# A change to a kernel

A Trainium2 kernel in Tile for eight cores. Each change is traced through the code before it is run; then its result is given, and at the end why.

## The inputs

From the reference program:

~~~python
D_MODEL = 1024
BATCH = 1
SEQ = 2048
DEPTH = 1
CHUNK = 64
Q_BLOCK = 2 * CHUNK
CONV_WIDTH = 31
D_CONV = D_MODEL // 2
SB_HEADS = 8
SB_HEAD_DIM = 64
D_SB = SB_HEADS * SB_HEAD_DIM
EPS = 1e-6
IN_SIZES = (2 * D_CONV, D_CONV, D_SB, D_SB, D_SB, D_SB, D_MODEL, D_MODEL)
D_IN = sum(IN_SIZES)
IN_SPLITS = tuple(int(i) for i in np.cumsum(IN_SIZES)[:-1])
kernel_name = "hybrid_conformer_conv_stickbreaking_gated"
_drawn_inputs = setup_float32
def setup_float32(seed: int = 0) -> dict:
    key = jax.random.key(0)
    ks = jax.random.split(key, 16)
    f32 = jnp.float32
    x = jax.random.normal(ks[0], (BATCH, SEQ, D_MODEL), f32)
    c = jax.random.normal(ks[1], (BATCH, D_MODEL), f32)
    w_ada = jax.random.normal(ks[2], (DEPTH, D_MODEL, 3 * D_MODEL), f32) * (0.1 * D_MODEL ** -0.5)
    b_small = 0.02 * jax.random.normal(ks[3], (DEPTH, 3 * D_MODEL), f32)
    b_ada = b_small + jnp.concatenate(
        [jnp.zeros((DEPTH, 2 * D_MODEL), f32), jnp.ones((DEPTH, D_MODEL), f32)], axis=-1)
    norm_g = 1.0 + 0.02 * jax.random.normal(ks[4], (DEPTH, D_MODEL), f32)
    w_in = jax.random.normal(ks[5], (DEPTH, D_MODEL, D_IN), f32) * D_MODEL ** -0.5
    q_gain = 1.0 + 0.02 * jax.random.normal(ks[6], (DEPTH, SB_HEAD_DIM), f32)
    k_gain = 1.0 + 0.02 * jax.random.normal(ks[7], (DEPTH, SB_HEAD_DIM), f32)
    w_dw = jax.random.normal(ks[8], (DEPTH, CONV_WIDTH, D_CONV), f32) * CONV_WIDTH ** -0.5
    b_dw = 0.02 * jax.random.normal(ks[9], (DEPTH, D_CONV), f32)
    ln_g = 1.0 + 0.02 * jax.random.normal(ks[10], (DEPTH, D_CONV), f32)
    ln_b = 0.02 * jax.random.normal(ks[11], (DEPTH, D_CONV), f32)
    w_conv_out = jax.random.normal(ks[12], (DEPTH, D_CONV, D_MODEL), f32) * D_CONV ** -0.5
    w_sb_out = jax.random.normal(ks[13], (DEPTH, D_SB, D_MODEL), f32) * D_SB ** -0.5
    w_out = jax.random.normal(ks[14], (DEPTH, D_MODEL, D_MODEL), f32) * D_MODEL ** -0.5
    return {"x": x, "c": c, "w_ada": w_ada, "b_ada": b_ada, "norm_g": norm_g, "w_in": w_in,
            "q_gain": q_gain, "k_gain": k_gain, "w_dw": w_dw, "b_dw": b_dw, "ln_g": ln_g,
            "ln_b": ln_b, "w_conv_out": w_conv_out, "w_sb_out": w_sb_out, "w_out": w_out}
def setup_float32(seed=0):
    import zlib
    import numpy as np
    out = dict(_drawn_inputs(seed))
    spreads = {}
    factors = {'norm_g': 6.537, 'q_gain': 8.0, 'k_gain': 8.0, 'b_dw': 7.866, 'ln_g': 8.0, 'ln_b': 8.0}
    for name, (base, spread) in spreads.items():
        noise = np.random.default_rng([zlib.crc32(name.encode()), seed]).standard_normal(out[name].shape)
        drawn = base * np.exp(spread * noise) if base else spread * noise
        out[name] = __import__('jax').numpy.asarray(drawn.astype(out[name].dtype))
    for name, factor in factors.items():
        out[name] = (out[name] * factor).astype(out[name].dtype)
    return out
def setup_inputs():
    return {k: jnp.asarray(v).astype(jnp.bfloat16) for k, v in setup_float32(0).items()}
~~~

## The kernel

This version passes the check below.

~~~python
import numpy as np
import ml_dtypes
from contextlib import ExitStack
import concourse.bass as bass
import concourse.tile as tile
from concourse import mybir
from concourse.replica_groups import get_cc_xor_peer_info
BF = mybir.dt.bfloat16
F32 = mybir.dt.float32
ACTF = mybir.ActivationFunctionType
ALU = mybir.AluOpType
AX = mybir.AxisListType
EPS = 1e-6
NC = 8
GROUPS = [list(range(NC))]
def input_shard_spec():
    cores = ("core_a", "core_b", "hbm")
    return {
        "w_ada": (None, None, cores),
        "b_ada": (None, cores),
    }
def _consts():
    eye = np.eye(128, dtype=np.float32)
    rev = eye[::-1].copy()
    a = np.arange(128)
    mask = np.where(a[None, :] > a[:, None], 0.0, -30000.0).astype(np.float32)
    ones = np.full((128, 128), 1.0 / 512, np.float32)
    return np.concatenate([eye, rev, mask, ones], axis=1).astype(ml_dtypes.bfloat16)
def kernel(tc, ins, outs):
    nc = tc.nc
    with ExitStack() as es:
        es.enter_context(tc.manual_schedule())
        _body(tc, nc, es, ins, outs[0])
def _body(tc, nc, es, ins, out):
    PE, ACT, DVE, POOL, SP = nc.tensor, nc.scalar, nc.vector, nc.gpsimd, nc.sync
    x32 = ins["x"][0].rearrange("(n h) d -> n h d", h=32)
    x128 = ins["x"][0].rearrange("(n h) d -> n h d", h=128)
    w_in = ins["w_in"][0].rearrange("(k p) n -> p k n", p=128)
    consts = nc.inline_tensor(_consts(), name="kconsts")
    eyef = nc.inline_tensor(np.eye(24, dtype=np.float32), name="keyef")
    flags = np.ones((NC, 128, 1), np.float32)
    flags[0] = 0.0
    flagt = nc.inline_tensor(flags, name="kflags")
    pw = es.enter_context(tc.sbuf_pool(name="pw", bufs=1))
    mm = es.enter_context(tc.psum_pool(name="mm", bufs=2))
    pa = es.enter_context(tc.sbuf_pool(name="pa", bufs=1))
    early = tc.sbuf_pool(name="early", bufs=1)
    pe_ = early.__enter__()
    p1 = tc.psum_pool(name="p1", bufs=1)
    pp = p1.__enter__()
    def load(dst, src, n=512):
        for c in range(0, src.shape[-1], n):
            SP.dma_start(out=dst[:, c : c + n], in_=src[:, c : c + n])
    cc = pe_.tile([128, 8], BF, name="cc")
    ACT.dma_start(out=cc[:], in_=ins["c"][0].rearrange("(p k) -> p k", k=8))
    wada = pe_.tile([128, 8, 384], BF, name="wada")
    wa = ins["w_ada"][0].rearrange("(p k) n -> p k n", k=8)
    for h in range(2):
        ACT.dma_start(out=wada[:, 4 * h : 4 * h + 4, :], in_=wa[:, 4 * h : 4 * h + 4, :])
    bada = pe_.tile([1, 384], BF, name="bada")
    POOL.dma_start(out=bada[:], in_=ins["b_ada"][:, :])
    kc = pw.tile([128, 512], BF, name="kc")
    POOL.dma_start(out=kc[:], in_=consts[:, :])
    eye = kc[:, 0:128]
    rev = kc[:, 128:256]
    maskb = kc[:, 256:384]
    on512 = kc[:, 384:512]
    ng = pe_.tile([8, 128], BF, name="ng")
    POOL.dma_start(out=ng[:], in_=ins["norm_g"][0].rearrange("(a b) -> a b", b=128))
    ef = pw.tile([24, 24], F32, name="ef")
    POOL.dma_start(out=ef[:], in_=eyef[:, :])
    wdwr = pe_.tile([31, 512], BF, name="wdwr")
    POOL.dma_start(out=wdwr[:], in_=ins["w_dw"][0])
    rows = pe_.tile([14, 128], BF, name="rows")
    POOL.dma_start(out=rows[12:13, 0:64], in_=ins["q_gain"][:, :])
    POOL.dma_start(out=rows[13:14, 0:64], in_=ins["k_gain"][:, :])
    pid = SP.partition_id()
    xt = pw.tile([128, 2, 1024], BF, name="xt")
    SP.dma_start(out=xt[:, 0, :], in_=x128[bass.ds(pid, 1), :, :].rearrange("a p d -> (a p) d"))
    SP.dma_start(out=xt[:, 1, :], in_=x128[bass.ds(pid + 8, 1), :, :].rearrange("a p d -> (a p) d"))
    wqkv = pw.tile([128, 8, 1536], BF, name="wqkv", tag="slotm")
    for k in range(2):
        load(wqkv[:, k, 0:1024], w_in[:, k, 1536:2560])
    epst = pw.tile([128, 1], F32, name="epst")
    DVE.memset(epst[:], EPS)
    zero = pw.tile([128, 1], F32, name="zero")
    DVE.memset(zero[:], 0.0)
    idle = pw.tile([128, 128], BF, name="idle")
    DVE.memset(idle[:], 0.0)
    def keep_warm(n):
        ps = mm.tile([128, 512], F32, name="warm_ps", tag="mm")
        for i in range(n):
            PE.matmul(ps[:], lhsT=idle[:], rhs=idle[:].unsqueeze(1).broadcast_to([128, 4, 128]), start=i == 0, stop=i == n - 1)
    keep_warm(6)
    ss = pe_.tile([128, 3], F32, name="ss")
    DVE.memset(ss[:], 1024.0)
    csg = pe_.tile([128, 8], F32, name="csg")
    ACT.activation(csg[:], cc[:], ACTF.Sigmoid)
    warm = pe_.tile([128, 1], F32, name="warm")
    ACT.activation(warm[:], epst[:], ACTF.Sqrt)
    cact = pe_.tile([128, 8], BF, name="cact")
    DVE.tensor_mul(cact[:], csg[:], cc[:])
    mod_ps = mm.tile([1, 384], F32, name="mod_ps", tag="mm")
    for k in range(8):
        PE.matmul(mod_ps[:], lhsT=cact[:, k : k + 1], rhs=wada[:, k, :], start=k == 0, stop=k == 7)
    modr = pe_.tile([1, 384], F32, name="modr")
    DVE.tensor_add(modr[:], mod_ps[:], bada[:])
    keep_warm(5)
    mod24 = pw.tile([24, 128], F32, name="mod24")
    with tc.collective(replica_groups=GROUPS, shared_outs=[mod24[:]], sems=1) as col:
        (sem,) = col.sems
        inc = col.remote_dma_broadcast_einops(
            mod24[:],
            modr[:].rearrange("o (j e) -> o j e", e=128),
            remote_sem=sem,
            repeat="R o j e -> S (R j o) e",
        )
        col.wait_inc(sem, inc, acquire=[mod24[:]])
    DVE.tensor_copy(wqkv[0:1, 2:8, 0:1].rearrange("p k o -> p (k o)"), modr[0:1, 0:6])
    for k in range(2, 8):
        load(wqkv[:, k, 0:1024], w_in[:, k, 1536:2560])
    xh = pe_.tile([64, 1024], BF, name="xh")
    SP.dma_start(
        out=xh[0:32, :], in_=x32[bass.ds((pid * 4 + 63) % 64, 1), :, :].rearrange("a p d -> (a p) d")
    )
    SP.dma_start(out=xh[32:64, :], in_=x32[bass.ds(pid * 4 + 31, 1), :, :].rearrange("a p d -> (a p) d"))
    flag = pw.tile([128, 1], F32, name="flag")
    SP.dma_start(out=flag[:], in_=flagt[bass.ds(pid, 1), :, :].rearrange("a p d -> (a p) d"))
    for k in range(8):
        load(wqkv[:, k, 1024:1536], w_in[:, k, 2560:3072])
    wglu = pw.tile([128, 8, 1024], BF, name="wglu", tag="slotg")
    for k in range(8):
        load(wglu[:, k, :], w_in[:, k, 0:1024])
    wgab = pw.tile([128, 8, 1024], BF, name="wgab", tag="sloth")
    wga = wgab[:, :, 0:512]
    wgb = wgab[:, :, 512:1024]
    for k in range(8):
        load(wga[:, k, :], w_in[:, k, 1024:1536])
    for k in range(8):
        load(wgb[:, k, :], w_in[:, k, 3072:3584])
    POOL.dma_start(out=rows[12:13, 64:128], in_=ins["q_gain"][:, :])
    POOL.dma_start(out=rows[13:14, 64:128], in_=ins["k_gain"][:, :])
    POOL.dma_start(out=rows[0:4, :], in_=ins["b_dw"][0].rearrange("(a b) -> a b", b=128))
    POOL.dma_start(out=rows[4:8, :], in_=ins["ln_g"][0].rearrange("(a b) -> a b", b=128))
    POOL.dma_start(out=rows[8:12, :], in_=ins["ln_b"][0].rearrange("(a b) -> a b", b=128))
    sq = pe_.tile([128, 1024], BF, name="sq")
    rs0 = pe_.tile([128, 3], F32, name="rs0")
    rs = pe_.tile([128, 3], F32, name="rs")
    dhi = pe_.tile([128, 3, 128], BF, name="dhi")
    dlo = pe_.tile([128, 3, 128], BF, name="dlo")
    def scale_diag(a):
        ACT.activation(rs0[:, a : a + 1], ss[:, a : a + 1], ACTF.Sqrt, scale=1.0 / 1024, bias=epst[:])
        DVE.reciprocal(rs[:, a : a + 1], rs0[:, a : a + 1])
        DVE.tensor_scalar(dhi[:, a, :], eye, rs[:, a : a + 1], None, op0=ALU.mult)
        DVE.scalar_tensor_tensor(dlo[:, a, :], eye, rs[:, a : a + 1], dhi[:, a, :], op0=ALU.mult, op1=ALU.subtract)
    sq2 = pe_.tile([128, 1024], BF, name="sq2")
    ACT.activation(sq[:], xt[:, 0, :], ACTF.Square, accum_out=ss[:, 0:1])
    DVE.scalar_tensor_tensor(
        sq2[:], xt[:, 1, :], 1.0, xt[:, 1, :], op0=ALU.mult, op1=ALU.mult, accum_out=ss[:, 1:2]
    )
    scale_diag(0)
    scale_diag(1)
    gps = mm.tile([128, 8], BF, name="gps", tag="mm")
    PE.transpose(gps[:], ng[:], eye[0:8, 0:8])
    ngc = pw.tile([128, 8], F32, name="ngc")
    DVE.tensor_copy(ngc[:], gps[:])
    hT = pw.tile([128, 8, 320], BF, name="hT")
    xps = [pp.tile([128, 2, 256], F32, name="xp", tag="x", bufs=4) for _ in range(4)]
    for q in range(4):
        for i in range(2):
            j = 2 * q + i
            for a in range(2):
                o_ = xps[q][:, i, 128 * a : 128 * a + 128]
                lw = xt[:, a, 128 * j : 128 * j + 128]
                PE.matmul(o_, lhsT=lw, rhs=dhi[:, a, :], start=True, stop=False)
                PE.matmul(o_, lhsT=lw, rhs=dlo[:, a, :], start=False, stop=True)
    keep_warm(3)
    mps = mm.tile([128, 24], F32, name="mps", tag="mm")
    PE.transpose(mps[:], mod24[:], ef[:])
    gs = pw.tile([128, 8], F32, name="gs")
    shf = pw.tile([128, 8], F32, name="shf")
    DVE.scalar_tensor_tensor(gs[:], mps[:, 8:16], 1.0, ngc[:], op0=ALU.add, op1=ALU.mult)
    DVE.tensor_copy(shf[:], mps[:, 0:8])
    def modulate(eng, o_, i_, j):
        if eng is DVE:
            DVE.tensor_scalar(o_, i_, gs[:, j : j + 1], shf[:, j : j + 1], op0=ALU.mult, op1=ALU.add)
        else:
            ACT.activation(o_, i_, ACTF.Identity, bias=shf[:, j : j + 1], scale=gs[:, j : j + 1])
    for j in range(8):
        modulate(
            (DVE, ACT)[j % 2],
            hT[:, j, :].rearrange("p (a c) -> p a c", a=2)[:, :, 32:160],
            xps[j // 2][:, j % 2, :].rearrange("p (a c) -> p a c", a=2),
            j,
        )
    def hrev(j):
        return hT[:, j, :].rearrange("p (a c) -> p a c", a=2)[:, :, 159:31:-1]
    def hone(j, a):
        return hT[:, j, 160 * a + 32 : 160 * a + 160]
    def hfwd(j):
        return hT[:, j, :].rearrange("p (a c) -> p a c", a=2)[:, :, 32:160]
    cols = pw.tile([128, 14], F32, name="cols")
    gain = pw.tile([128, 1], F32, name="gain")
    wdwT = pw.tile([128, 4, 31], F32, name="wdwT")
    wdwB = pw.tile([128, 4, 31], BF, name="wdwB")
    diags = {}
    def small_columns():
        rps = mm.tile([128, 14], BF, name="rps", tag="mm")
        PE.transpose(rps[:], rows[:], eye[0:14, 0:14])
        dps = mm.tile([128, 4, 32], BF, name="dps", tag="mm")
        for t in range(4):
            PE.transpose(dps[:, t, 0:31], wdwr[:, 128 * t : 128 * t + 128], eye[0:31, 0:31])
        DVE.tensor_copy(cols[:], rps[:])
        DVE.tensor_scalar(gain[:], cols[:, 12:13], cols[:, 13:14], 0.125, op0=ALU.mult, op1=ALU.mult)
        DVE.tensor_copy(wdwT[:], dps[:, :, 0:31])
        DVE.tensor_copy(wdwB[:], dps[:, :, 0:31])
    def build_diag(t, eng, n=31):
        d = pa.tile([128, 31, 128], BF, name="diag", tag="diag", bufs=2)
        diags[t] = d
        eng.tensor_mul(
            d[:, 0:n, :],
            eye.unsqueeze(1).broadcast_to([128, n, 128]),
            wdwB[:, t, 0:n].unsqueeze(2).broadcast_to([128, n, 128]),
        )
    snd = pe_.tile([64, 8, 4, 128], BF, name="snd")
    sndv = pe_.tile([64, 8, 2, 128], BF, name="sndv")
    rcv = pw.tile([128, 8, 4, 128], BF, name="rcv")
    DVE.memset(rcv[64:128], 0.0)
    rcvv = pw.tile([64, 8, 2, 128], BF, name="rcvv")
    def qk_mm(a, i):
        qk = pp.tile([128, 512], F32, name="qk", tag="x", bufs=4)
        for k in range(8):
            PE.matmul(qk[:], lhsT=hone(k, a), rhs=wqkv[:, k, 512 * i : 512 * i + 512], start=k == 0, stop=k == 7)
        sqk = pe_.tile([128, 512], F32, name="sqk", tag="sqk", bufs=2)
        ACT.activation(sqk[:], qk[:], ACTF.Square)
        s8 = pe_.tile([128, 8], F32, name="s8", tag="s8", bufs=2)
        DVE.tensor_reduce(s8[:], sqk[:].rearrange("p (h d) -> p h d", d=64), axis=AX.X, op=ALU.add)
        r8 = pe_.tile([128, 8], F32, name="r8", tag="r8", bufs=2)
        ACT.activation(r8[:], s8[:], ACTF.Sqrt, scale=1.0 / 64, bias=epst[:])
        i8 = pe_.tile([128, 8], F32, name="i8", tag="i8", bufs=2)
        DVE.reciprocal(i8[:], r8[:])
        qn = pe_.tile([128, 8, 64], BF, name="qn", tag="qn", bufs=3)
        DVE.tensor_mul(
            qn[:], qk[:].rearrange("p (h d) -> p h d", d=64), i8[:].unsqueeze(2).broadcast_to([128, 8, 64])
        )
        return qn
    def qk_tr(a, i, qn):
        tq = pp.tile([128, 4, 128], BF, name="tq", tag="t", bufs=2)
        for hp in range(4):
            PE.transpose(tq[:, hp, :], qn[:, 2 * hp : 2 * hp + 2, :].rearrange("p h d -> p (h d)"), rev)
        sv = snd[:, :, 2 * i + a, :].rearrange("p (m b) t -> p m b t", b=2)
        if i == 0:
            DVE.tensor_scalar(sv[:, :, 0, :], tq[0:64], gain[0:64, :], None, op0=ALU.mult)
            ACT.activation(sv[:, :, 1, :], tq[64:128], ACTF.Copy, scale=gain[64:128, :])
        else:
            DVE.tensor_copy(sv[:, :, 0, :], tq[0:64])
            ACT.copy(sv[:, :, 1, :], tq[64:128])
    vp = {}
    def v_half(hp, i):
        if i == 0:
            vp[hp] = mm.tile([128, 2, 256], F32, name="vps", tag="mm")
        vps = vp[hp]
        m = 2 * hp + i
        for k in range(8):
            PE.matmul(
                vps[:, i, :],
                lhsT=wqkv[:, k, 1024 + 128 * m : 1152 + 128 * m],
                rhs=hrev(k),
                start=k == 0,
                stop=k == 7,
            )
        if i == 1:
            sv = sndv[:, 4 * hp : 4 * hp + 4, :, :].rearrange("p (m a) c t -> p m a (c t)", a=2)
            DVE.tensor_copy(sv[:, :, 0, :], vps[0:64])
            ACT.copy(sv[:, :, 1, :], vps[64:128])
    def v_mm(hp):
        v_half(hp, 0)
        v_half(hp, 1)
    q0 = qk_mm(0, 0)
    small_columns()
    build_diag(0, POOL)
    build_diag(1, POOL)
    q1 = qk_mm(0, 1)
    q2 = qk_mm(1, 0)
    qk_tr(0, 0, q0)
    q3 = qk_mm(1, 1)
    qk_tr(0, 1, q1)
    v_mm(0)
    qk_tr(1, 0, q2)
    v_half(1, 0)
    qk_tr(1, 1, q3)
    ACT.activation(sq[0:64, :], xh[:], ACTF.Square, accum_out=ss[0:64, 2:3])
    scale_diag(2)
    v_half(1, 1)
    f2 = "p r c t -> p r (c t)"
    with tc.collective(replica_groups=GROUPS, shared_outs=[rcv[0:64], rcvv[:]], sems=2) as col:
        for d_, s_, sem in ((rcv[0:64], snd[:], col.sems[0]), (rcvv[:], sndv[:], col.sems[1])):
            inc = col.remote_dma_broadcast_einops(
                d_.rearrange(f2), s_.rearrange(f2), remote_sem=sem, rearrange="R p S f -> S p R f"
            )
            col.wait_inc(sem, inc, acquire=[d_])
    wm = pw.tile([128, 8, 2048], BF, name="wm", tag="slotm")
    for c in range(4):
        for k in range(8):
            load(wm[:, k, 512 * c : 512 * c + 512], w_in[:, k, 3584 + 512 * c : 4096 + 512 * c])
    wco = pw.tile([128, 4, 1024], BF, name="wco")
    for k in range(4):
        load(wco[:, k, :], ins["w_conv_out"][0, 128 * k : 128 * k + 128, :])
    wsb = pw.tile([128, 4, 1024], BF, name="wsb")
    for k in range(4):
        load(wsb[:, k, :], ins["w_sb_out"][0, 128 * k : 128 * k + 128, :])
    hps = pp.tile([128, 8, 64], F32, name="hps", tag="x", bufs=4)
    for j in range(8):
        lw = xh[:, 128 * j : 128 * j + 128]
        PE.matmul(hps[:, j, :], lhsT=lw, rhs=dhi[0:64, 2, 0:64], start=True, stop=False)
        PE.matmul(hps[:, j, :], lhsT=lw, rhs=dlo[0:64, 2, 0:64], start=False, stop=True)
    for j in range(8):
        halo_o = hT[:, j, :].rearrange("p (a c) -> p a c", a=2)[:, :, 0:32]
        modulate((DVE, ACT)[j % 2], halo_o, hps[:, j, :].rearrange("p (a c) -> p a c", a=2), j)
    p1.__exit__(None, None, None)
    early.__exit__(None, None, None)
    pl = es.enter_context(tc.sbuf_pool(name="pl", bufs=1))
    mm2 = es.enter_context(tc.psum_pool(name="mm2", bufs=1))
    zp = es.enter_context(tc.psum_pool(name="zp", bufs=2))
    tpp = es.enter_context(tc.psum_pool(name="tpp", bufs=2))
    op_ = es.enter_context(tc.psum_pool(name="op", bufs=1))
    turn = [0]
    def bank(shape, name):
        turn[0] = (turn[0] + 1) % 3
        if turn[0] == 2:
            return mm2.tile(shape, F32, name=name, tag="mm2")
        return mm.tile(shape, F32, name=name, tag="mm")
    u = pw.tile([128, 4, 320], BF, name="u")
    ga = pw.tile([128, 4, 256], BF, name="ga")
    gb = pw.tile([64, 8, 256], BF, name="gb")
    sm = pw.tile([128, 16, 256], BF, name="sm")
    yam = sm[:, 0:8, :]
    vsb = pa.tile([128, 16, 64], BF, name="vsb")
    def glu(t):
        b_ps = bank([128, 320], "b_ps")
        for k in range(8):
            PE.matmul(b_ps[:], lhsT=wglu[:, k, 512 + 128 * t : 640 + 128 * t], rhs=hT[:, k, :], start=k == 0, stop=k == 7)
            yield 320
        sg = pw.tile([128, 320], F32, name="sg", tag="sg", bufs=1)
        ACT.activation(sg[:], b_ps[:], ACTF.Sigmoid)
        a_ps = bank([128, 320], "a_ps")
        for k in range(8):
            PE.matmul(a_ps[:], lhsT=wglu[:, k, 128 * t : 128 * t + 128], rhs=hT[:, k, :], start=k == 0, stop=k == 7)
            yield 320
        DVE.tensor_mul(u[:, t, :], a_ps[:], sg[:])
        DVE.tensor_scalar(u[:, t, 0:32], u[:, t, 0:32], flag[:], None, op0=ALU.mult)
    def proj256(ps, w, c0):
        for k in range(8):
            PE.matmul(ps, lhsT=w[:, k, c0 : c0 + 128], rhs=hfwd(k), start=k == 0, stop=k == 7)
            yield 256
    def gate(w, hp):
        g_ps = bank([128, 2, 256], "g_ps")
        for i in range(2):
            yield from proj256(g_ps[:, i, :], w, 256 * hp + 128 * i)
        sg = pw.tile([128, 2, 256], F32, name="sgg", tag="sgg", bufs=1)
        ACT.activation(sg[:], g_ps[:], ACTF.Sigmoid)
        return g_ps, sg
    def gate_a(hp):
        g_ps, sg = yield from gate(wga, hp)
        DVE.tensor_mul(ga[:, 2 * hp : 2 * hp + 2, :], g_ps[:], sg[:])
    def gate_b(hp):
        g_ps, sg = yield from gate(wgb, hp)
        gv = gb[:, 4 * hp : 4 * hp + 4, :].rearrange("p (m a) t -> p m a t", a=2)
        DVE.tensor_mul(gv[:, :, 0, :], g_ps[0:64], sg[0:64])
        DVE.tensor_mul(gv[:, :, 1, :], g_ps[64:128], sg[64:128])
    def mgate(hp):
        m_ps = bank([128, 2, 256], "m_ps")
        for i in range(2):
            yield from proj256(m_ps[:, i, :], wm, 256 * hp + 128 * i)
        ACT.activation(sm[:, 2 * hp : 2 * hp + 2, :], m_ps[:], ACTF.Sigmoid)
    uc = pl.tile([128, 4, 256], F32, name="uc")
    ucb = pl.tile([128, 4, 256], BF, name="ucb")
    def conv(t, n=31):
        c_ps = bank([128, 2, 128], "c_ps")
        uv = u[:, t, :].rearrange("p (a c) -> p a c", a=2)
        for j in range(n):
            PE.matmul(c_ps[:], lhsT=diags[t][:, j, :], rhs=uv[:, :, j + 2 : j + 130], start=j == 0, stop=j == n - 1)
            yield 256
        cv = c_ps[:].rearrange("p a c -> p (a c)")
        ACT.activation(uc[:, t, :], cv, ACTF.Identity, bias=cols[:, t : t + 1])
        if n == 31:
            ACT.activation(ucb[:, t, :], cv, ACTF.Identity, bias=cols[:, t : t + 1])
    def conv_dve(t, j0):
        uv = u[:, t, :].rearrange("p (a c) -> p a c", a=2)
        ucv = uc[:, t, :].rearrange("p (a c) -> p a c", a=2)
        for j in range(j0, 31):
            src = uv[:, :, j + 2 : j + 130]
            if j == 0:
                DVE.tensor_scalar(ucv, src, wdwT[:, t, 0:1], cols[:, t : t + 1], op0=ALU.mult, op1=ALU.add)
            else:
                DVE.scalar_tensor_tensor(ucv, src, wdwT[:, t, j : j + 1], ucv, op0=ALU.mult, op1=ALU.add)
            yield
    def conv_round():
        for t in (2, 3):
            ACT.activation(ucb[:, t, :], uc[:, t, :], ACTF.Copy)
        yield 0
    u3 = pl.tile([128, 4, 256], BF, name="u3")
    xsq = pl.tile([128, 4, 256], BF, name="xsq")
    r0 = pl.tile([128, 256], F32, name="r0")
    r1 = pl.tile([128, 256], F32, name="r1")
    def ln_mean():
        mean = bank([128, 256], "mean")
        for t in range(4):
            PE.matmul(mean[:], lhsT=on512, rhs=ucb[:, t, :], start=t == 0, stop=t == 3)
            yield 256
        for t in range(4):
            DVE.tensor_sub(uc[:, t, :], uc[:, t, :], mean[:])
            ACT.activation(xsq[:, t, :], uc[:, t, :], ACTF.Square)
    def ln_var():
        var = bank([128, 256], "var")
        for t in range(4):
            PE.matmul(var[:], lhsT=on512, rhs=xsq[:, t, :], start=t == 0, stop=t == 3)
            yield 256
        ACT.activation(r0[:], var[:], ACTF.Sqrt, bias=epst[:])
        DVE.reciprocal(r1[:], r0[:])
    def ln_out(t):
        DVE.tensor_mul(uc[:, t, :], uc[:, t, :], r1[:])
        sl = pl.tile([128, 256], F32, name="sl", tag="sl", bufs=2)
        ACT.activation(sl[:], uc[:, t, :], ACTF.Sigmoid, scale=cols[:, 4 + t : 5 + t], bias=cols[:, 8 + t : 9 + t])
        DVE.tensor_scalar(
            uc[:, t, :], uc[:, t, :], cols[:, 4 + t : 5 + t], cols[:, 8 + t : 9 + t], op0=ALU.mult, op1=ALU.add
        )
        POOL.tensor_mul(sl[:], sl[:], ga[:, t, :])
        DVE.tensor_mul(u3[:, t, :], uc[:, t, :], sl[:])
        yield 0
    def ya(cp):
        y_ps = bank([128, 2, 256], "y_ps")
        for i in range(2):
            c0 = 256 * cp + 128 * i
            for k in range(4):
                PE.matmul(y_ps[:, i, :], lhsT=wco[:, k, c0 : c0 + 128], rhs=u3[:, k, :], start=k == 0, stop=k == 3)
                yield 256
        DVE.tensor_mul(yam[:, 2 * cp : 2 * cp + 2, :], y_ps[:], sm[:, 2 * cp : 2 * cp + 2, :])
    wo_ = {}
    def load_wo():
        wo = pw.tile([128, 8, 1024], BF, name="wo", tag="slotg")
        wo_[0] = wo
        for k in range(8):
            load(wo[:, k, :], ins["w_out"][0, 128 * k : 128 * k + 128, :])
    gbc = pl.tile([128, 1024], F32, name="gbc")
    def gate_bc():
        for q in range(2):
            g_ps = bank([128, 512], "gb_ps")
            for i in range(4):
                j = 16 + 4 * q + i
                PE.matmul(
                    g_ps[:, 128 * i : 128 * i + 128],
                    lhsT=ef[0:24, j : j + 1].broadcast_to([24, 128]),
                    rhs=mod24[:],
                    start=True,
                    stop=True,
                )
                yield 128
            ACT.copy(gbc[:, 512 * q : 512 * q + 512], g_ps[:])
    def gate_wout(k0, k1):
        for k in range(k0, k1):
            POOL.tensor_mul(wo_[0][:, k, :], wo_[0][:, k, :], gbc[:])
    def kcol(t):
        return rcv[:, t % 8, 2 + t // 8, :]
    def vtrans():
        v_ps = tpp.tile([128, 16, 64], BF, name="v_ps", tag="tp")
        for t in range(16):
            PE.transpose(v_ps[:, t, :], rcvv[:, t % 8, t // 8, :], eye[0:64, 0:64])
        ACT.copy(vsb[:], v_ps[:])
    ostile = pl.tile([64, 2, 8, 128], BF, name="ostile")
    sw = {}
    def keys(t0, n):
        r = t0 % 8
        v = rcv[:, :, 2 + t0 // 8, :]
        return v[:, r : (r - n if r >= n else None) : -1, :]
    def score_chunk(T, c):
        nb = T + 1
        if c == 0:
            s = pa.tile([128, 2049], F32, name="s", tag="s", bufs=2)
            w = pa.tile([128, 2048], BF, name="w", tag="w", bufs=2)
            sw[T] = (s, w)
            POOL.memset(s[:, 0:1], 1.0)
        s, w = sw[T]
        qv = rcv[:, T % 8, T // 8, :]
        n = min(4, nb - c)
        z = zp.tile([128, 4, 128], F32, name="z", tag="z")
        b = 0
        if c == 0:
            PE.matmul(z[:, 0, :], lhsT=eye, rhs=maskb, start=True, stop=False)
            PE.matmul(z[:, 0, :], lhsT=qv, rhs=kcol(T), start=False, stop=True)
            b = 1
        while b < n:
            t0 = T - (c + b)
            m = min(n - b, t0 % 8 + 1)
            PE.matmul(z[:, b : b + m, :], lhsT=qv, rhs=keys(t0, m), start=True, stop=True)
            b += m
        ACT.activation(
            s[:, 1 + 128 * c : 1 + 128 * (c + n)],
            z[:, 0:n, :].rearrange("p b k -> p (b k)"),
            ACTF.Sigmoid,
            scale=-1.0,
        )
    def stick(T, a, b):
        s, w = sw[T]
        init = 1.0 if a == 0 else s[:, a : a + 1]
        DVE.tensor_tensor_scan(
            s[:, 1 + a : 1 + b],
            s[:, 1 + a : 1 + b],
            zero[:].broadcast_to([128, b - a]),
            init,
            op0=ALU.mult,
            op1=ALU.max,
        )
        POOL.tensor_sub(w[:, a:b], s[:, a:b], s[:, 1 + a : 1 + b])
    def first_half(T):
        nb = T + 1
        for c in range(0, nb, 4):
            score_chunk(T, c)
            if c == 4 and nb > 8:
                stick(T, 0, 1024)
            if c + 4 >= nb:
                stick(T, 1024 if nb > 8 else 0, 128 * nb)
            yield
    def second_half(T):
        nb = T + 1
        s, w = sw[T]
        o_ps = op_.tile([128, 64], F32, name="o_ps", tag="o")
        chunks = list(range(0, nb, 8))
        wts = []
        for c in chunks:
            n = min(8, nb - c)
            tp = tpp.tile([128, 1024], BF, name="wt_ps", tag="tp")
            for i in range(n):
                PE.transpose(tp[:, 128 * i : 128 * i + 128], w[:, 128 * (c + i) : 128 * (c + i) + 128], eye)
            wt = pa.tile([128, 1024], BF, name="wt", tag="wt", bufs=2)
            ACT.copy(wt[:, 0 : 128 * n], tp[:, 0 : 128 * n])
            wts.append(wt)
            yield
        for c, wt in zip(chunks, wts):
            for i in range(min(8, nb - c)):
                b = c + i
                PE.matmul(
                    o_ps[:],
                    lhsT=wt[:, 128 * i : 128 * i + 128],
                    rhs=vsb[:, T - b, :],
                    start=b == 0,
                    stop=b == nb - 1,
                )
            if c != chunks[-1]:
                yield
        ob = pa.tile([128, 64], BF, name="ob", tag="ob", bufs=2)
        ACT.copy(ob[:], o_ps[:])
        yield
        ot = op_.tile([64, 128], BF, name="ot", tag="o")
        PE.transpose(ot[:], ob[:], rev)
        ACT.copy(ostile[:, T // 8, T % 8, :], ot[:])
        yield
    late = {}
    def open_late():
        t = pw.tile([128, 16384], BF, name="late", tag="slotm")
        t2 = pw.tile([128, 8192], BF, name="late2", tag="sloth")
        late["fall"] = [
            t2[:].rearrange("p (q r d) -> p q r d", q=2, r=8),
            t[:, 0:8192].rearrange("p (q r d) -> p q r d", q=2, r=8),
        ]
        late["fin"] = [t[:, 8192:9216], t[:, 9216:10240]]
        late["orecv"] = [t[0:64, 10240 + 1024 * i : 11264 + 1024 * i].rearrange("p (r d) -> p r d", r=8) for i in range(2)]
        late["yT"] = [t[:, 12288 + 1024 * i : 13312 + 1024 * i].rearrange("p (r d) -> p r d", r=8) for i in range(2)]
        late["og"] = [t[:, 14336 + 512 * i : 14848 + 512 * i].rearrange("p (r d) -> p r d", r=4) for i in range(2)]
        cm = tc.collective(
            replica_groups=GROUPS,
            shared_outs=[late["fall"][0], late["fall"][1], late["orecv"][0], late["orecv"][1]],
            sems=6,
        )
        late["cm"] = cm
        late["col"] = cm.__enter__()
    def send_o(a):
        col = late["col"]
        sem = col.sems[4 + a]
        inc = col.remote_dma_broadcast_einops(
            late["orecv"][a], ostile[:, a], remote_sem=sem, rearrange="R p S f -> S p R f"
        )
        col.wait_inc(sem, inc, acquire=[late["orecv"][a]])
    def final_y(a):
        ts_ = slice(128 * a, 128 * a + 128)
        og = late["og"][a]
        orv = late["orecv"][a].rearrange("p (m b) t -> p m b t", b=2)
        gv = gb[:].rearrange("p (m b) t -> p m b t", b=2)
        for b in range(2):
            DVE.tensor_mul(og[64 * b : 64 * b + 64], orv[:, :, b, :], gv[:, :, b, ts_])
        yT = late["yT"][a]
        for q in range(2):
            y_ps = bank([128, 4, 128], "yb_ps")
            for i in range(4):
                c0 = 512 * q + 128 * i
                for k in range(4):
                    PE.matmul(y_ps[:, i, :], lhsT=wsb[:, k, c0 : c0 + 128], rhs=og[:, k, :], start=k == 0, stop=k == 3)
                    yield 128
            tmp = pl.tile([128, 4, 128], F32, name="ytmp", tag="ytmp", bufs=2)
            DVE.tensor_mul(tmp[:], y_ps[:], sm[:, 8 + 4 * q : 12 + 4 * q, ts_])
            DVE.tensor_add(yT[:, 4 * q : 4 * q + 4, :], tmp[:], yam[:, 4 * q : 4 * q + 4, ts_])
    def final_out(a):
        yT = late["yT"][a]
        fin = late["fin"][a]
        wo = wo_[0]
        for q in range(2):
            f_ps = bank([128, 512], "f_ps")
            qs = slice(512 * q, 512 * q + 512)
            PE.matmul(f_ps[:], lhsT=eye, rhs=xt[:, a, qs], start=True, stop=False)
            yield 512
            for k in range(8):
                PE.matmul(f_ps[:], lhsT=yT[:, k, :], rhs=wo[:, k, qs], start=False, stop=k == 7)
                yield 512
            ACT.copy(fin[:, qs], f_ps[:])
    def gather():
        pieces = [(a, q) for a in (1, 0) for q in range(2)]
        fall = late["fall"]
        col = late["col"]
        for arm in tc.SwitchCoreId([mybir.EngineType.Pool], n=128):
            rank = arm.logical % NC
            if rank:
                peer = get_cc_xor_peer_info(arm.logical, rank, node_id_4=arm.node_id_4)
                for i, (a, q) in enumerate(pieces):
                    col.remote_dma(
                        fall[a][:, q, rank, :],
                        late["fin"][a][:, 512 * q : 512 * q + 512],
                        remote_sem=col.sems[i],
                        pid=peer.peer_pid,
                        routing_id=peer.peer_routing_id,
                        dma_engine_mask=peer.peer_dma_mask,
                    )
            else:
                total = 0
                for r in range(1, NC):
                    peer = get_cc_xor_peer_info(arm.logical + r, r, node_id_4=arm.node_id_4)
                    total += bin(peer.peer_dma_mask).count("1")
                col.wait_entry_barrier(synchronizes=[fall[0], fall[1]])
                for i, (a, q) in enumerate(pieces):
                    col.wait_inc(col.sems[i], total, acquire=[fall[a][:, q]])
        late["cm"].__exit__(None, None, None)
        with tc.If(pid == 0):
            for a, q in pieces:
                o_ = out[0, 1024 * a : 1024 * a + 1024, 512 * q : 512 * q + 512].rearrange("(r p) d -> p r d", p=128)
                SP.dma_start(out=o_[:, 0, :], in_=late["fin"][a][:, 512 * q : 512 * q + 512])
                SP.dma_start(out=o_[:, 1:8, :], in_=fall[a][:, q, 1:8, :])
    def call(f, *args):
        f(*args)
        yield 0
    def taps():
        yield from conv_dve(3, 0)
        yield from conv_dve(2, PE_TAPS)
    PE_TAPS = 16
    def stream():
        for t in (3, 2, 0, 1):
            yield from glu(t)
        yield from call(load_wo)
        yield from gate_bc()
        for hp in range(2):
            yield from gate_a(hp)
        yield from conv(0)
        yield from call(build_diag, 2, POOL, PE_TAPS)
        yield from conv(1)
        for hp in range(2):
            yield from gate_b(hp)
        yield from conv(2, PE_TAPS)
        for hp in range(6):
            yield from mgate(hp)
        for _ in tap:
            pass
        yield from conv_round()
        yield from ln_mean()
        yield from mgate(6)
        yield from ln_var()
        yield from mgate(7)
        for t in range(4):
            yield from ln_out(t)
        yield from call(open_late)
        yield from call(send_o, 1)
        for cp in range(4):
            yield from ya(cp)
        yield from final_y(1)
        yield from final_out(1)
    tap = taps()
    work = stream()
    def fill(n):
        while n > 0:
            c = next(work, None)
            if c is None:
                return
            n -= c
    def more_taps(n):
        for _ in range(n):
            next(tap, None)
    fill(10240)
    prev = None
    for T in range(15, -1, -1):
        x = 880 if T >= 8 else 1000
        for i, _ in enumerate(first_half(T)):
            fill(x)
            if T < 15 and i % 2 == 1:
                more_taps(3)
        if 5 <= T <= 12:
            gate_wout(12 - T, 13 - T)
        if T == 15:
            vtrans()
        if prev is not None:
            for _ in second_half(prev):
                fill(x)
            more_taps(1)
        prev = T
    for _ in second_half(0):
        fill(1000)
    send_o(0)
    fill(10**9)
    for g in (final_y, final_out):
        for _ in g(0):
            pass
    gather()
~~~

## The check

Each version is built for the chip and then run in the instruction-level simulator with its race detector on. The run must end, and the outputs must be finite and agree with the reference within bounds. A version can fail by a data race, a semaphore race, a deadlock, NaN or inf, wrong values, a read of memory that it has not written, or a refusal by the build. The simulator fills memory that was never written with NaN and refuses most reads of bytes that still belong to an earlier tile. Tile gives a tile its slot at its first write; tiles of one tag take their slots in the order in which the code first writes them, while other ready work may be reordered; a deadlock over slots is found when the kernel is built. The race detector takes semaphore waits and drains, with what follows from them, as order. Queue order serves between TensorE's matmuls and transposes, except in the row-tile case below; on another engine it does not order a compute instruction's write after an earlier compute instruction's read, whatever the distance. It also counts as data races, when nothing orders them, two engines on one PSUM bank and 32-partition quadrant, reads included; two matmuls from different row tiles of one tiling mode into one bank and quadrant; and two Pool instructions in which different Q7 cores both read or both write the same 16 partitions, the cores being counted from each operand's start partition. A wait on an engine's compute instruction covers its earlier compute instructions. Most reads of SBUF or PSUM bytes last written under another tensor's name are refused, padding included.

## Change 1, to the kernel above

~~~diff
--- before.py
+++ after.py
@@ -81,8 +81,8 @@
     wqkv = pw.tile([128, 8, 1536], BF, name="wqkv", tag="slotm")
     for k in range(2):
         load(wqkv[:, k, 0:1024], w_in[:, k, 1536:2560])
-    epst = pw.tile([128, 1], F32, name="epst")
-    DVE.memset(epst[:], EPS)
+    mhalf = pw.tile([128, 1], F32, name="mhalf")
+    DVE.memset(mhalf[:], -0.5)
     zero = pw.tile([128, 1], F32, name="zero")
     DVE.memset(zero[:], 0.0)
     idle = pw.tile([128, 128], BF, name="idle")
@@ -96,8 +96,6 @@
     DVE.memset(ss[:], 1024.0)
     csg = pe_.tile([128, 8], F32, name="csg")
     ACT.activation(csg[:], cc[:], ACTF.Sigmoid)
-    warm = pe_.tile([128, 1], F32, name="warm")
-    ACT.activation(warm[:], epst[:], ACTF.Sqrt)
     cact = pe_.tile([128, 8], BF, name="cact")
     DVE.tensor_mul(cact[:], csg[:], cc[:])
     mod_ps = mm.tile([1, 384], F32, name="mod_ps", tag="mm")
@@ -138,19 +136,17 @@
         load(wga[:, k, :], w_in[:, k, 1024:1536])
     for k in range(8):
         load(wgb[:, k, :], w_in[:, k, 3072:3584])
-    POOL.dma_start(out=rows[12:13, 64:128], in_=ins["q_gain"][:, :])
-    POOL.dma_start(out=rows[13:14, 64:128], in_=ins["k_gain"][:, :])
-    POOL.dma_start(out=rows[0:4, :], in_=ins["b_dw"][0].rearrange("(a b) -> a b", b=128))
-    POOL.dma_start(out=rows[4:8, :], in_=ins["ln_g"][0].rearrange("(a b) -> a b", b=128))
-    POOL.dma_start(out=rows[8:12, :], in_=ins["ln_b"][0].rearrange("(a b) -> a b", b=128))
+    rcv = pw.tile([128, 8, 4, 128], BF, name="rcv")
     sq = pe_.tile([128, 1024], BF, name="sq")
     rs0 = pe_.tile([128, 3], F32, name="rs0")
     rs = pe_.tile([128, 3], F32, name="rs")
     dhi = pe_.tile([128, 3, 128], BF, name="dhi")
     dlo = pe_.tile([128, 3, 128], BF, name="dlo")
     def scale_diag(a):
-        ACT.activation(rs0[:, a : a + 1], ss[:, a : a + 1], ACTF.Sqrt, scale=1.0 / 1024, bias=epst[:])
-        DVE.reciprocal(rs[:, a : a + 1], rs0[:, a : a + 1])
+        POOL.tensor_scalar(
+            rs0[:, a : a + 1], ss[:, a : a + 1], 1.0 / 1024, EPS, op0=ALU.mult, op1=ALU.add
+        )
+        POOL.tensor_tensor(rs[:, a : a + 1], rs0[:, a : a + 1], mhalf[:], op=ALU.pow)
         DVE.tensor_scalar(dhi[:, a, :], eye, rs[:, a : a + 1], None, op0=ALU.mult)
         DVE.scalar_tensor_tensor(dlo[:, a, :], eye, rs[:, a : a + 1], dhi[:, a, :], op0=ALU.mult, op1=ALU.subtract)
     sq2 = pe_.tile([128, 1024], BF, name="sq2")
@@ -160,6 +156,12 @@
     )
     scale_diag(0)
     scale_diag(1)
+    POOL.dma_start(out=rows[12:13, 64:128], in_=ins["q_gain"][:, :])
+    POOL.dma_start(out=rows[13:14, 64:128], in_=ins["k_gain"][:, :])
+    POOL.dma_start(out=rows[0:4, :], in_=ins["b_dw"][0].rearrange("(a b) -> a b", b=128))
+    POOL.dma_start(out=rows[4:8, :], in_=ins["ln_g"][0].rearrange("(a b) -> a b", b=128))
+    POOL.dma_start(out=rows[8:12, :], in_=ins["ln_b"][0].rearrange("(a b) -> a b", b=128))
+    POOL.memset(rcv[64:128], 0.0)
     gps = mm.tile([128, 8], BF, name="gps", tag="mm")
     PE.transpose(gps[:], ng[:], eye[0:8, 0:8])
     ngc = pw.tile([128, 8], F32, name="ngc")
@@ -181,6 +183,9 @@
     shf = pw.tile([128, 8], F32, name="shf")
     DVE.scalar_tensor_tensor(gs[:], mps[:, 8:16], 1.0, ngc[:], op0=ALU.add, op1=ALU.mult)
     DVE.tensor_copy(shf[:], mps[:, 0:8])
+    mhl = pw.tile([24, 2, 128], BF, name="mhl")
+    DVE.tensor_copy(mhl[:, 0, :], mod24[:])
+    DVE.tensor_sub(mhl[:, 1, :], mod24[:], mhl[:, 0, :])
     def modulate(eng, o_, i_, j):
         if eng is DVE:
             DVE.tensor_scalar(o_, i_, gs[:, j : j + 1], shf[:, j : j + 1], op0=ALU.mult, op1=ALU.add)
@@ -224,8 +229,6 @@
         )
     snd = pe_.tile([64, 8, 4, 128], BF, name="snd")
     sndv = pe_.tile([64, 8, 2, 128], BF, name="sndv")
-    rcv = pw.tile([128, 8, 4, 128], BF, name="rcv")
-    DVE.memset(rcv[64:128], 0.0)
     rcvv = pw.tile([64, 8, 2, 128], BF, name="rcvv")
     def qk_mm(a, i):
         qk = pp.tile([128, 512], F32, name="qk", tag="x", bufs=4)
@@ -236,9 +239,9 @@
         s8 = pe_.tile([128, 8], F32, name="s8", tag="s8", bufs=2)
         DVE.tensor_reduce(s8[:], sqk[:].rearrange("p (h d) -> p h d", d=64), axis=AX.X, op=ALU.add)
         r8 = pe_.tile([128, 8], F32, name="r8", tag="r8", bufs=2)
-        ACT.activation(r8[:], s8[:], ACTF.Sqrt, scale=1.0 / 64, bias=epst[:])
+        POOL.tensor_scalar(r8[:], s8[:], 1.0 / 64, EPS, op0=ALU.mult, op1=ALU.add)
         i8 = pe_.tile([128, 8], F32, name="i8", tag="i8", bufs=2)
-        DVE.reciprocal(i8[:], r8[:])
+        POOL.tensor_tensor(i8[:], r8[:], mhalf[:].broadcast_to([128, 8]), op=ALU.pow)
         qn = pe_.tile([128, 8, 64], BF, name="qn", tag="qn", bufs=3)
         DVE.tensor_mul(
             qn[:], qk[:].rearrange("p (h d) -> p h d", d=64), i8[:].unsqueeze(2).broadcast_to([128, 8, 64])
@@ -278,12 +281,12 @@
         v_half(hp, 1)
     q0 = qk_mm(0, 0)
     small_columns()
-    build_diag(0, POOL)
-    build_diag(1, POOL)
     q1 = qk_mm(0, 1)
     q2 = qk_mm(1, 0)
     qk_tr(0, 0, q0)
     q3 = qk_mm(1, 1)
+    build_diag(0, POOL)
+    build_diag(1, POOL)
     qk_tr(0, 1, q1)
     v_mm(0)
     qk_tr(1, 0, q2)
@@ -396,12 +399,11 @@
                 DVE.scalar_tensor_tensor(ucv, src, wdwT[:, t, j : j + 1], ucv, op0=ALU.mult, op1=ALU.add)
             yield
     def conv_round():
-        for t in (2, 3):
+        for t in (3,):
             ACT.activation(ucb[:, t, :], uc[:, t, :], ACTF.Copy)
         yield 0
     u3 = pl.tile([128, 4, 256], BF, name="u3")
     xsq = pl.tile([128, 4, 256], BF, name="xsq")
-    r0 = pl.tile([128, 256], F32, name="r0")
     r1 = pl.tile([128, 256], F32, name="r1")
     def ln_mean():
         mean = bank([128, 256], "mean")
@@ -416,8 +418,8 @@
         for t in range(4):
             PE.matmul(var[:], lhsT=on512, rhs=xsq[:, t, :], start=t == 0, stop=t == 3)
             yield 256
-        ACT.activation(r0[:], var[:], ACTF.Sqrt, bias=epst[:])
-        DVE.reciprocal(r1[:], r0[:])
+        DVE.tensor_scalar(r1[:], var[:], EPS, None, op0=ALU.add)
+        POOL.tensor_tensor(r1[:], r1[:], mhalf[:].broadcast_to([128, 256]), op=ALU.pow)
     def ln_out(t):
         DVE.tensor_mul(uc[:, t, :], uc[:, t, :], r1[:])
         sl = pl.tile([128, 256], F32, name="sl", tag="sl", bufs=2)
@@ -425,7 +427,7 @@
         DVE.tensor_scalar(
             uc[:, t, :], uc[:, t, :], cols[:, 4 + t : 5 + t], cols[:, 8 + t : 9 + t], op0=ALU.mult, op1=ALU.add
         )
-        POOL.tensor_mul(sl[:], sl[:], ga[:, t, :])
+        DVE.tensor_mul(sl[:], sl[:], ga[:, t, :])
         DVE.tensor_mul(u3[:, t, :], uc[:, t, :], sl[:])
         yield 0
     def ya(cp):
@@ -448,14 +450,15 @@
             g_ps = bank([128, 512], "gb_ps")
             for i in range(4):
                 j = 16 + 4 * q + i
-                PE.matmul(
-                    g_ps[:, 128 * i : 128 * i + 128],
-                    lhsT=ef[0:24, j : j + 1].broadcast_to([24, 128]),
-                    rhs=mod24[:],
-                    start=True,
-                    stop=True,
-                )
-                yield 128
+                for h in range(2):
+                    PE.matmul(
+                        g_ps[:, 128 * i : 128 * i + 128],
+                        lhsT=eye[0:24, j : j + 1].broadcast_to([24, 128]),
+                        rhs=mhl[:, h, :],
+                        start=h == 0,
+                        stop=h == 1,
+                    )
+                yield 256
             ACT.copy(gbc[:, 512 * q : 512 * q + 512], g_ps[:])
     def gate_wout(k0, k1):
         for k in range(k0, k1):
@@ -606,25 +609,22 @@
         for q in range(2):
             f_ps = bank([128, 512], "f_ps")
             qs = slice(512 * q, 512 * q + 512)
-            PE.matmul(f_ps[:], lhsT=eye, rhs=xt[:, a, qs], start=True, stop=False)
-            yield 512
             for k in range(8):
-                PE.matmul(f_ps[:], lhsT=yT[:, k, :], rhs=wo[:, k, qs], start=False, stop=k == 7)
+                PE.matmul(f_ps[:], lhsT=yT[:, k, :], rhs=wo[:, k, qs], start=k == 0, stop=k == 7)
                 yield 512
-            ACT.copy(fin[:, qs], f_ps[:])
-    def gather():
-        pieces = [(a, q) for a in (1, 0) for q in range(2)]
+            DVE.tensor_add(fin[:, qs], f_ps[:], xt[:, a, qs])
+    def gather(a):
         fall = late["fall"]
         col = late["col"]
         for arm in tc.SwitchCoreId([mybir.EngineType.Pool], n=128):
             rank = arm.logical % NC
             if rank:
                 peer = get_cc_xor_peer_info(arm.logical, rank, node_id_4=arm.node_id_4)
-                for i, (a, q) in enumerate(pieces):
+                for q in range(2):
                     col.remote_dma(
                         fall[a][:, q, rank, :],
                         late["fin"][a][:, 512 * q : 512 * q + 512],
-                        remote_sem=col.sems[i],
+                        remote_sem=col.sems[2 * a + q],
                         pid=peer.peer_pid,
                         routing_id=peer.peer_routing_id,
                         dma_engine_mask=peer.peer_dma_mask,
@@ -634,12 +634,14 @@
                 for r in range(1, NC):
                     peer = get_cc_xor_peer_info(arm.logical + r, r, node_id_4=arm.node_id_4)
                     total += bin(peer.peer_dma_mask).count("1")
-                col.wait_entry_barrier(synchronizes=[fall[0], fall[1]])
-                for i, (a, q) in enumerate(pieces):
-                    col.wait_inc(col.sems[i], total, acquire=[fall[a][:, q]])
-        late["cm"].__exit__(None, None, None)
+                if a == 1:
+                    col.wait_entry_barrier(synchronizes=[fall[0], fall[1]])
+                for q in range(2):
+                    col.wait_inc(col.sems[2 * a + q], total, acquire=[fall[a][:, q]])
+    def output(a):
+        fall = late["fall"]
         with tc.If(pid == 0):
-            for a, q in pieces:
+            for q in range(2):
                 o_ = out[0, 1024 * a : 1024 * a + 1024, 512 * q : 512 * q + 512].rearrange("(r p) d -> p r d", p=128)
                 SP.dma_start(out=o_[:, 0, :], in_=late["fin"][a][:, 512 * q : 512 * q + 512])
                 SP.dma_start(out=o_[:, 1:8, :], in_=fall[a][:, q, 1:8, :])
@@ -648,38 +650,39 @@
         yield 0
     def taps():
         yield from conv_dve(3, 0)
-        yield from conv_dve(2, PE_TAPS)
-    PE_TAPS = 16
+    PE_TAPS = 31
     def stream():
         for t in (3, 2, 0, 1):
             yield from glu(t)
         yield from call(load_wo)
-        yield from gate_bc()
         for hp in range(2):
             yield from gate_a(hp)
         yield from conv(0)
         yield from call(build_diag, 2, POOL, PE_TAPS)
         yield from conv(1)
+        yield from gate_bc()
         for hp in range(2):
             yield from gate_b(hp)
         yield from conv(2, PE_TAPS)
-        for hp in range(6):
-            yield from mgate(hp)
+        yield from mgate(0)
         for _ in tap:
             pass
         yield from conv_round()
         yield from ln_mean()
+        yield from mgate(1)
+        yield from ln_var()
+        for t in range(4):
+            yield from mgate(2 + t)
+            yield from ln_out(t)
         yield from mgate(6)
-        yield from ln_var()
         yield from mgate(7)
-        for t in range(4):
-            yield from ln_out(t)
+        for cp in range(4):
+            yield from ya(cp)
         yield from call(open_late)
         yield from call(send_o, 1)
-        for cp in range(4):
-            yield from ya(cp)
         yield from final_y(1)
         yield from final_out(1)
+        yield from call(gather, 1)
     tap = taps()
     work = stream()
     def fill(n):
@@ -694,7 +697,7 @@
     fill(10240)
     prev = None
     for T in range(15, -1, -1):
-        x = 880 if T >= 8 else 1000
+        x = 1040 if T >= 8 else 1000
         for i, _ in enumerate(first_half(T)):
             fill(x)
             if T < 15 and i % 2 == 1:
@@ -715,4 +718,7 @@
     for g in (final_y, final_out):
         for _ in g(0):
             pass
-    gather()
+    gather(0)
+    late["cm"].__exit__(None, None, None)
+    output(1)
+    output(0)
~~~

### Trace

1. The hunks in order.
- `epst` becomes `mhalf` (-0.5); the `warm` Sqrt is dropped.
- `rcv` is declared earlier. Its memset of `rcv[64:128]` moves from DVE to POOL, behind the late `rows` DMAs.
- `scale_diag` and `qk_mm` use POOL `tensor_scalar` plus `pow` instead of ACT Sqrt plus DVE reciprocal.
- New `mhl` [24, 2, 128] bf16 in `pw`.
- `build_diag(0)` and `build_diag(1)` move after `q3`.
- `conv_round` handles t=3 only. `r0` goes, `r1` is raised to a power on POOL, and the `sl` product moves to DVE.
- `gate_bc` makes two bf16 matmuls per block and yields 256.
- `final_out` adds `xt` on DVE. `gather` splits by `a`, with sems `2 * a + q`, and `output` is separate.
- `PE_TAPS` is 31. `stream` is reordered: `gate_bc` goes after `conv(1)`, and `ya` before `open_late`.
- `x` is 1040 for T >= 8; the tail calls `gather(0)`, the collective exit, then both outputs.

2. Does a removed name still have a reader? `epst` was read in `warm`, `scale_diag`, `qk_mm` and `ln_var`, and all four are rewritten. `r0` was read only by the removed reciprocal. `mhalf` is written by `DVE.memset(mhalf[:], -0.5)` before any use, and `mhl` is written on DVE from the acquired `mod24`. These names are sound.

3. Space, with pieces padded to 32 bytes: before the change `pw` is 126592, `pa` 46912 and `early` 37536, together 211040 bytes. The change adds 512 (`mhl`) and drops 32 (`warm`), giving 211520. The limit is about 208 KiB. The later phase replaces `early` with `pl`, formerly 26624 and now 25600. It fits.

4. Does `pow` keep the values? `rs0 = ss/1024 + EPS`, then power -0.5, equals the former reciprocal root. `ss` is preset to 1024, so rows 64-127 of column 2 are finite. The operands lie in SBUF; `var` in PSUM is read by DVE, and POOL then sees only `r1`. Whether POOL accepts `pow` the Trainium skill does not say.

5. POOL's memset on `rcv[64:128]`: counted from its start partition, core 0 writes partitions 64-79. The preceding pow writes `rs` on 128 partitions, where core 4 holds 64-79. Between them stand only POOL DMA starts, and no wait on the pow is visible. The next POOL compute, `r8`, waits on DVE's `s8`, which does not cover the memset. The Trainium skill's GPSIMD page states that consecutive Pool instructions are no barrier between cores. Under the check's literal rule on 16 partitions this is a possible race, though the bytes differ.

6. `gate_bc` arithmetic: `eye[0:24, j]` is one-hot in row j, with j from 16 to 23, so hi plus lo gives `mod24` row j. Each 128-column group closes before the next starts in the bank, so a later start cannot hurt an earlier sum. The values are right once it runs.

7. When does `gate_bc` run relative to its reader? The reader is
`POOL.tensor_mul(wo_[0][:, k, :], wo_[0][:, k, :], gbc[:])`, called under `if 5 <= T <= 12: gate_wout(12 - T, 13 - T)`. The sole writer is `ACT.copy(gbc[:, 512 * q : 512 * q + 512], g_ps[:])` inside `gate_bc`, pulled through `fill`. The code's issue order must therefore be counted.

8. `fill(10240)` takes 32 units of 320, exactly 10240. Four `glu` make 64 units, so 32 remain. `fill(1040)` takes 4 units of 320 (1280), or 5 of 256: 1040, 784, 528, 272, 16, -240. Zero yields cost nothing.

9. Fills before the first `gate_wout`, at T=12: `first_half` for T=15, 14, 13 and 12 has 16, 15, 14 and 13 blocks, each 4 chunks, making 16 fills. `second_half(15)` runs in iteration 14 and `second_half(14)` in iteration 13. Each yields twice for transposes, once between products, once after `ob` and once at the end: 5, making 10 fills. The call of `gate_wout` stands before `second_half(prev)` of T=12, so the total is 26.

10. The first 8 fills finish the `glu` units. The other 18 take 18 x 5 = 90 units of 256. Ahead of `gate_bc` now stand `gate_a` (2 x 16 = 32), `conv(0)` (31) and `conv(1)` (31), 94 units. At T=12 the stream is at the 27th tap of `conv(1)`, and `gate_bc` has not started. Even its first half needs four more units and another pull for the copy.

11. Does another line write `gbc` earlier, or does Tile turn the order round? `gbc = pl.tile([128, 1024], F32, name="gbc")` only declares it, and no memset touches it. Dependencies follow the order in which the code issues accesses, so the read at T=12 cannot wait for a write that the code issues later. `gate_wout(0, 1)` reads all 1024 columns of a never-written tile. In the old order `gate_bc` came directly after `load_wo`: with 880 (3 units of 320, 4 of 256, 7 of 128) it was done many fills before T=12. The move closes that gap the wrong way.

12. The remaining order: the stream up to `send_o(1)` weighs 105728. By the end of T=8 it has 10240 + 63 x 1280 = 90880. At the last ostile write of T=8, inside T=7, it has 97024, so `ostile[:, 1]` is complete first. T=5 starts `second_half(6)` at 105216, after `gate_wout(7, 8)`, so `final_out(1)` follows all scaling. `gather(1)` waits on core 0 for peers that need only `send_o(1)`, already issued, so no cycle appears. Sems 0-3 keep one piece each. `tap` is drained before `conv_round`, and `conv(2)` at 31 taps writes `ucb` itself.

13. Weighing: the memset in step 5 is a possible race under a literal rule. The read of `gbc` is fixed by program order on every schedule and has no writer before it, so it ranks first. The forecast is a read of unwritten memory.

Verdict before the run: it reads memory that it has not written, or goes out of bounds (chance of passing: 4 in 100).

### Result

The version read memory that it had not written, or went out of bounds.

~~~text
concourse.bass_interp.WorkerFailure: Worker process crashed during simulation: 1 (exit code 1), 2 (exit code 1), 3 (exit code 1), 4 (exit code 1), 5 (exit code 1), 6 (exit code 1), 7 (exit code 1), 8 (exit code 1)
Worker 1 raised RuntimeError: Attempt to read data for sbuf tensor gbc_604 (id: 82) accessed memory that's potentially conflicting with
- xh_194 (line 120, id: 24)
- sq_242 (line 140, id: 29)
- rs0_243 (line 141, id: 30)
~~~

## Trying a fix

Steps 7 to 11 found this: gbc_604 (id 82) is the unwritten `gbc`, and xh_194, sq_242 and rs0_243 are `early` tiles. A repair that leaves `gate_wout` where it is must issue both copies before fill 27. Step 5's `rcv` memset is the other likely fault, so it returns to DVE.

~~~diff
--- before.py
+++ after.py
@@ -162,5 +162,5 @@
     POOL.dma_start(out=rows[4:8, :], in_=ins["ln_g"][0].rearrange("(a b) -> a b", b=128))
     POOL.dma_start(out=rows[8:12, :], in_=ins["ln_b"][0].rearrange("(a b) -> a b", b=128))
-    POOL.memset(rcv[64:128], 0.0)
+    DVE.memset(rcv[64:128], 0.0)
     gps = mm.tile([128, 8], BF, name="gps", tag="mm")
     PE.transpose(gps[:], ng[:], eye[0:8, 0:8])
@@ -660,6 +660,6 @@
         yield from conv(0)
         yield from call(build_diag, 2, POOL, PE_TAPS)
+        yield from gate_bc()
         yield from conv(1)
-        yield from gate_bc()
         for hp in range(2):
             yield from gate_b(hp)
~~~

Ahead of `gate_bc` now stand 32 + 31 = 63 units, and its 8 end at 71, well inside the 90 units issued before the first `gate_wout`. Later totals and all tile sizes stay the same. DVE writes the zeros of `rcv`, so no Pool operand starts at partition 64. What remains is the mid-loop `gather(1)`, whose two separate switches the crash may have hidden. Chance of passing: 80 in 100.

The patched version passed the check.

The pass confirms that `gbc` is written before its first read and that the two `gather` calls are accepted; no chip ran it. Moving `gate_bc` cures the fault and gives up only its place behind `conv(1)`. Directly after `load_wo` is another place, with more room. The DVE memset gives up a part of the change, its move to POOL; neither its need nor the fault guessed in step 5 is proven.

## Why change 1 failed

The deciding rule comes from the check: most reads of bytes that still belong to an earlier tile are refused. Tile's dependencies follow the order in which the code issues accesses, so they make no read wait for a write that the code issues after it. Before the change, `gate_bc` stood directly after `load_wo`, so both copies were issued well ahead of T=12's `gate_wout`.

A chip would be harmed too, by the code's own order (not run): slice k=0 of `wo` would be multiplied by leftovers. Later slices would be sound, since both copies are issued before T=11's call.

The trace in hindsight. Steps 7 to 11 decided it, and they hold. A clause of step 12 is false, and the verdict does not rest on it: `gather(1)` does not wait on core 0 through `col.wait_inc`, which only declares the count and holds no engine, even inside a switch arm; core 0's later accesses to the acquired parts of `fall`, such as the reads in `output`, wait for it. That step's finding of no cycle stands. Recounted and agreeing: 211040 and 211520 bytes in step 3, the 27th tap of `conv(1)` in step 10, 105728, 90880, 97024 and 105216 in step 12. The first run reached simulation, so the build took POOL's `pow`, the doubt of step 4, and the patched version keeps it. Step 5's memset of `rcv[64:128]` was not reported by the failing run, which broke off on `gbc`.

To carry over. When a change moves a producer within a generator that is pulled by a work budget, count the pulls up to the first consumer outside that generator, and check that the producer's last write of the bytes it reads is issued before it.
